# A change to a kernel

A Trainium2 kernel in Tile for eight cores. Each change is traced through the code before it is run; then its result is given, and at the end why.

## The inputs

From the reference program:

~~~python
D_MODEL = 1024
BATCH = 1
SEQ = 1024
DEPTH = 1
POOL_GROUPS = 4
POOL_WINDOWS = (2, 4, 8, 16)
POOL_GROUP_W = 128
POOL_W = POOL_GROUPS * POOL_GROUP_W
POOL_OUT_GROUP_W = D_MODEL // POOL_GROUPS
ATTN_HEADS = 16
HEAD_DIM = 64
ATTN_W = ATTN_HEADS * HEAD_DIM
Q_BLOCK = 128
N_BRANCH = 2
IN_W = POOL_W + 3 * ATTN_W + ATTN_HEADS + N_BRANCH * D_MODEL
PEER_HEADS = 8
N_KEYS = 128
N_EXPERTS = N_KEYS * N_KEYS
PEER_HALF = 128
PEER_KEY_DIM = 2 * PEER_HALF
PEER_TOPK = 16
TOK_CHUNK = 128
N_MOD = 6
EPS = 1e-6
NEG_INF = -1e30
kernel_name = "hybrid_pool_fox_peer_adaln_block"
_drawn_inputs = setup_float32
def setup_float32(seed: int = 0) -> dict:
    key = jax.random.key(0)
    ks = jax.random.split(key, 20)
    nrm = jax.random.normal
    d = D_MODEL
    x = nrm(ks[0], (BATCH, SEQ, d), jnp.float32)
    c = nrm(ks[1], (BATCH, d), jnp.float32)
    w_mod = nrm(ks[2], (DEPTH, d, N_MOD * d), jnp.float32) * (0.5 * d ** -0.5)
    b_mod = nrm(ks[3], (DEPTH, N_MOD * d), jnp.float32) * 0.02
    norm1_g = 1.0 + 0.02 * nrm(ks[4], (DEPTH, d), jnp.float32)
    w_in = nrm(ks[5], (DEPTH, d, IN_W), jnp.float32) * d ** -0.5
    b_f = jax.random.uniform(ks[6], (DEPTH, ATTN_HEADS), jnp.float32, 1.0, 4.0)
    w_pool = nrm(ks[7], (DEPTH, POOL_GROUPS, POOL_GROUP_W, POOL_OUT_GROUP_W), jnp.float32) * POOL_GROUP_W ** -0.5
    pool_scale = 1.0 + 0.02 * nrm(ks[8], (DEPTH, d), jnp.float32)
    w_out = nrm(ks[9], (DEPTH, d, d), jnp.float32) * d ** -0.5
    norm2_g = 1.0 + 0.02 * nrm(ks[10], (DEPTH, d), jnp.float32)
    peer_w_query = nrm(ks[11], (DEPTH, d, PEER_HEADS * PEER_KEY_DIM), jnp.float32) * d ** -0.5
    peer_sub_keys = nrm(ks[12], (DEPTH, PEER_HEADS, 2, N_KEYS, PEER_HALF), jnp.float32) * PEER_HALF ** -0.5
    peer_u = nrm(ks[13], (DEPTH, N_EXPERTS, d), jnp.float32) * d ** -0.5
    peer_v = nrm(ks[14], (DEPTH, N_EXPERTS, d), jnp.float32) * PEER_HEADS ** -0.5
    final_g = 1.0 + 0.02 * nrm(ks[15], (d,), jnp.float32)
    return {"x": x, "c": c, "w_mod": w_mod, "b_mod": b_mod, "norm1_g": norm1_g,
            "w_in": w_in, "b_f": b_f, "w_pool": w_pool, "pool_scale": pool_scale,
            "w_out": w_out, "norm2_g": norm2_g, "peer_w_query": peer_w_query,
            "peer_sub_keys": peer_sub_keys, "peer_u": peer_u, "peer_v": peer_v,
            "final_g": final_g}
def setup_float32(seed=0):
    import zlib
    import numpy as np
    out = dict(_drawn_inputs(seed))
    spreads = {}
    factors = {'norm1_g': 5.014, 'pool_scale': 19.243, 'norm2_g': 31.448, 'final_g': 7.76}
    for name, (base, spread) in spreads.items():
        noise = np.random.default_rng([zlib.crc32(name.encode()), seed]).standard_normal(out[name].shape)
        drawn = base * np.exp(spread * noise) if base else spread * noise
        out[name] = __import__('jax').numpy.asarray(drawn.astype(out[name].dtype))
    for name, factor in factors.items():
        out[name] = (out[name] * factor).astype(out[name].dtype)
    return out
def setup_inputs():
    return {k: jnp.asarray(v).astype(jnp.bfloat16) for k, v in setup_float32(0).items()}
~~~

## The kernel

This version passes the check below. Parts that the changes do not touch are left out, as marked.

~~~python
import numpy as np
import ml_dtypes
import concourse.bass as bass
from concourse import mybir
from concourse.kernels.custom_comms import mesh
ALL = ("core_a", "core_b", "hbm")
G = [list(range(8))]
F32 = mybir.dt.float32
BF = mybir.dt.bfloat16
U32 = mybir.dt.uint32
AF = mybir.ActivationFunctionType
OP = mybir.AluOpType
AX = mybir.AxisListType
# ... lines 14 to 21 stand in the diff
        "peer_u": (None, ALL, None),
        "peer_v": (None, ALL, None),
    }
def _tables():
    bf = ml_dtypes.bfloat16
    ident = np.eye(128, dtype=np.float32).astype(bf)
    tri = np.where(np.arange(128)[None, :] <= np.arange(128)[:, None], 0.0, -1e30).astype(bf)
    iota = np.broadcast_to(np.arange(128, dtype=np.float32), (128, 128)).astype(bf)
    ones = np.ones((128, 128), dtype=bf)
    triu = (np.arange(128)[:, None] <= np.arange(128)[None, :]).astype(np.float32).astype(bf)
    cst = np.concatenate([ident, tri, iota, ones, triu], axis=1)
# ... lines 33 to 44 left out
    return cst, fsel, band
def kernel(tc, ins, outs):
    nc = tc.nc
    V, S, P, T, SY = nc.vector, nc.scalar, nc.gpsimd, nc.tensor, nc.sync
    cst_np, fsel_np, band_np = _tables()
    cst_d = nc.inline_tensor(cst_np, name="cst_tab")
    fsel_d = nc.inline_tensor(fsel_np, name="fsel_tab")
    band_d = nc.inline_tensor(band_np, name="band_tab")
    with tc.sbuf_pool(name="arena", bufs=1) as pool, tc.psum_pool(name="ps", bufs=1) as psp:
        def at(off_k, shape, dt, name, bufs=1):
            return pool.tile(shape, dt, name=name, tag=name, offset=int(off_k * K), bufs=bufs)
        misc = [192 * K]
        def keep(shape, dt, name):
            n = int(np.prod(shape[1:])) * mybir.dt.size(dt)
            o = misc[0]
            misc[0] += (n + 31) // 32 * 32
            return pool.tile(shape, dt, name=name, tag=name, offset=o, bufs=1)
        def psa(shape, dt, name):
            return psp.tile(shape, dt, name=name, tag="a", bufs=4)
        def psb(shape, dt, name):
            return psp.tile(shape, dt, name=name, tag="b", bufs=2)
# ... lines 66 to 89 stand in the diff
        kz = [at(128.5, [128, 1024], BF, "kz0"), at(130.5, [128, 1024], BF, "kz1")]
# ... lines 91 to 183 stand in the diff
            for j in range(8):
                SY.dma_start(out=urs[j][:], in_=ins["peer_u"][0, j * 128:(j + 1) * 128, :])
            SY.dma_start(out=wout[:], in_=ins["w_out"][0].rearrange("(k p) e -> p k e", p=128))
# ... lines 187 to 206 stand in the diff
            t = psa([128, 512], F32, name)
            for k in range(8):
                T.matmul(t[:], lhsT=w[:, k, 0:128], rhs=hA[:, k, hf * 512:(hf + 1) * 512],
                         start=(k == 0), stop=(k == 7))
# ... lines 211 to 246 stand in the diff
                if i:
                    terms = [(0, i, 0), (1, i, 0), (0, i - 1, 1), (1, i - 1, 1)]
                else:
                    terms = [(0, 0, 2), (0, 0, 3), (1, 0, 2)]
                for n, (s_, ti, b) in enumerate(terms):
                    T.matmul(t[:, i % 4, :], lhsT=ut[:, s_, ti, :], rhs=band[:, b, :], start=(n == 0),
                             stop=(n == len(terms) - 1))
            (S.copy if hf else V.tensor_copy)(out=tk(pl, hf), in_=t[:].rearrange("p i t -> p (i t)"))
        fx = keep([128, 2, 8, 2], F32, "fx")
        fe = keep([128, 8, 2], F32, "fe")
# ... lines 257 to 264 stand in the diff
            for a in range(2):
                V.tensor_tensor_scan(out=fx[:, 1, :, a], data0=ones[:, 0:8], data1=fx[:, 0, :, a], initial=0.0,
                                     op0=OP.mult, op1=OP.add)
            V.tensor_tensor(out=fx[:, 1], in0=fx[:, 1], in1=fx[:, 0], op=OP.subtract)
            V.tensor_copy(out=fb[:, 0], in_=fx[:])
            V.tensor_tensor(out=fb[:, 1], in0=fx[:], in1=fb[:, 0], op=OP.subtract)
            for s_ in range(2):
                for a in range(2):
                    c0 = 64 * (1 - a)
                    for c1 in (c0, c0 + 32):
                        li = V.tensor_copy(out=lz[:, s_, :, :, c1], in_=fb[:, s_, :, :, a])
            return li
        def frows():
            fps = psb([128, 1024], F32, "fps")
            for i in range(8):
                for n, (s_, kd) in enumerate(((0, 0), (0, 1), (1, 0), (1, 1))):
                    T.matmul(fps[:, i * 128:(i + 1) * 128], lhsT=lz[:, s_, kd, i, :], rhs=(ones if kd else triu),
                             start=(n == 0), stop=(n == 3))
            fhi = at(172, [128, 1024], BF, "fhi")
            S.copy(out=fhi[:], in_=fps[:])
            V.scalar_tensor_tensor(out=kz[0][64:128], in0=fhi[64:128], scalar=fsel[64:128, 0:1], in1=fps[64:128],
# ... lines 286 to 294 stand in the diff
            T.matmul(t2[:], lhsT=wpool[:], rhs=pl[:, cs], start=True, stop=True)
# ... lines 296 to 310 stand in the diff
        pooling(0)
        pooling(1)
        ysend = at(50, [128, 8, 128], BF, "ysend")
        units = [(i, a) for i in range(7, -1, -1) for a in range(2)]
        pend, ybs = [], {}
        sps_, st_, p_, ptp_, pt_ = {}, {}, {}, {}, {}
        def s_mm(n):
            i, a = units[n]
            L = (i + 1) * 128
            D = L - 128
            sps = sps_[n] = psb([128, 1024], F32, "sps")
            for o in range(0, D, 512):
                w = min(512, D - o)
                T.matmul(sps[:, o:o + w], lhsT=qz[a][:, D:L], rhs=kz[a][:, o:o + w], start=True, stop=True)
            T.matmul(sps[:, D:L], lhsT=qz[a][:, D:L], rhs=kz[a][:, D:L], start=True, stop=False)
            T.matmul(sps[:, D:L], lhsT=ident, rhs=tri, start=False, stop=True)
        def s_max(n):
            L = (units[n][0] + 1) * 128
            st = st_[n] = pool.tile([128, 4], F32, name="st", tag="st", offset=(174 * K), bufs=6)
            V.tensor_reduce(out=st[:, 0:1], in_=sps_[n][:, 0:L], axis=AX.X, op=OP.max, negate=True)
        def s_exp(n):
            L = (units[n][0] + 1) * 128
            p = p_[n] = at(162.25, [128, 1024], BF, "p", bufs=4)
            S.activation(out=p[:, 0:L], in_=sps_[n][:, 0:L], func=AF.Exp, bias=st_[n][:, 0:1],
                         accum_out=st_[n][:, 1:2])
        def s_norm(n):
            L = (units[n][0] + 1) * 128
            st, p = st_[n], p_[n]
            V.reciprocal(out=st[:, 2:3], in_=st[:, 1:2])
            P.tensor_scalar(out=p[:, 0:L], in0=p[:, 0:L], scalar1=st[:, 2:3], scalar2=0.5, op0=OP.mult, op1=OP.mult)
        def p_tr(n):
            i, a = units[n]
            ptp = psa([128, 8, 128], BF, "ptp")
            for j in range(i + 1):
                T.transpose(ptp[:, j, :], p_[n][:, j * 128:(j + 1) * 128], ident)
            pt = pt_[n] = at(154.25, [128, 8, 128], BF, "pt", bufs=3)
            (V.tensor_copy if a else S.copy)(out=pt[:, 0:i + 1, :], in_=ptp[:, 0:i + 1, :])
        def p_v(n):
            i, a = units[n]
            if a == 0:
                ybs[i] = psa([128, 128], F32, "ybp")
            for j in range(i + 1):
                T.matmul(ybs[i][:], lhsT=vz[a][:, j, :], rhs=pt_[n][:, j, :], start=(a == 0 and j == 0),
                         stop=(a == 1 and j == i))
        def y_out(i):
            cs = slice(i * 128, i * 128 + 128)
            yt = at(151.25, [128, 128], F32, "yt", bufs=2)
            V.scalar_tensor_tensor(out=yt[:], in0=tgb[:, cs], scalar=1.0, in1=ybs[i][:], op0=OP.add, op1=OP.mult)
            P.tensor_tensor(out=ysend[:, i, :], in0=yaG[:, cs], in1=yt[:], op=OP.add)
        gz = {}
        def gate_mm(nm, hf, k0):
            if k0 == 0:
                gz[nm] = psa([128, 512], F32, "z" + nm)
            for k in range(k0, k0 + 2):
# ... lines 365 to 371 stand in the diff
        gate("ga", 1)
        E = mybir.EngineType
        N = len(units)
        with tc.manual_schedule(engines={E.PE, E.Activation, E.DVE, E.Pool}):
            for n in range(N + 6):
                if n < N:
                    s_mm(n)
                    s_max(n)
                    s_exp(n)
                if 1 <= n <= N:
                    s_norm(n - 1)
                if n >= 6 and units[n - 6][1] == 1:
                    y_out(units[n - 6][0])
                if n >= 1 and work:
                    work.pop(0)()
                if 3 <= n < N + 3:
                    p_tr(n - 3)
                if 5 <= n < N + 5:
                    p_v(n - 5)
        yrecv = keep([128, 8, 128], BF, "yrecv")
        mesh.tile_mesh_alltoall_device(tc, yrecv[:], ysend[:], replica_groups=G)
        xT = keep([128, 8, 128], BF, "xT")
        xtp = psa([128, 8, 128], BF, "xtp")
        for k in range(8):
            T.transpose(xtp[:, k, :], xt[:, k * 128:(k + 1) * 128], ident)
        S.copy(out=xT[:], in_=xtp[:])
        UT = at(0, [128, 16, 8, 128], BF, "UT")
        skT = at(60, [128, 16, 128], BF, "skT")
        for b in range(2):
            tp = psa([128, 8, 128], BF, "tp")
            for k in range(8):
                T.transpose(tp[:, k, :], skr[:, b * 8 + k, :], ident)
            nc.any.tensor_copy(out=skT[:, b * 8:b * 8 + 8, :], in_=tp[:])
        uev = []
        def utrans(j, eng, big=False):
            ur = urs[j] if j < 8 else at(144, [128, 1024], BF, "ur2", bufs=8)
            if j >= 8:
                SY.dma_start(out=ur[:], in_=ins["peer_u"][0, j * 128:(j + 1) * 128, :])
            tp = (psb if big else psa)([128, 8, 128], BF, "tp")
            for k in range(8):
                T.transpose(tp[:, k, :], ur[:, k * 128:(k + 1) * 128], ident)
            def ev(e):
                {"S": S.copy, "V": V.tensor_copy}[e](out=UT[:, j], in_=tp[:])
            if eng:
                ev(eng)
            else:
                uev.append(ev)
        for j in range(6):
            utrans(j, "SV"[j % 2])
        S.activation(out=warm[:], in_=ysend[:, 0, 0:1], func=AF.Sqrt, scale=0.0, bias=epsT[:])
        x1 = keep([128, 8, 128], F32, "x1")
        sq2 = at(112, [128, 8, 128], BF, "sqn2")
        xg = at(114, [128, 8, 128], F32, "xg")
        for m in range(8):
            t = psa([128, 128], F32, "prj")
            for r in range(8):
                T.matmul(t[:], lhsT=wout[:, r, m * 128:(m + 1) * 128],
                         rhs=yrecv[:, r, :], start=(r == 0), stop=(r == 7))
            V.scalar_tensor_tensor(out=x1[:, m, :], in0=t[:], scalar=gt1[:, m:m + 1], in1=xT[:, m, :],
                                   op0=OP.mult, op1=OP.add)
            S.activation(out=sq2[:, m, :], in_=x1[:, m, :], func=AF.Square)
            P.tensor_scalar(out=xg[:, m, :], in0=x1[:, m, :], scalar1=g2s[:, m:m + 1], scalar2=None, op0=OP.mult)
        ssp = psa([128, 128], F32, "n2ss")
        for k in range(8):
            T.matmul(ssp[:], lhsT=ones, rhs=sq2[:, k, :], start=(k == 0), stop=(k == 7))
        for j in range(6, 12):
            utrans(j, None, big=j in (6, 7))
        rr2 = keep([128, 128], F32, "rr2")
        S.activation(out=rr2[:], in_=ssp[:], func=AF.Sqrt, bias=epsT[:], scale=1.0 / 1024)
        V.reciprocal(out=rr2[:], in_=rr2[:])
        h2T = keep([128, 2, 8, 64], BF, "h2T")
        for kh in range(2):
            ks = slice(4 * kh, 4 * kh + 4)
            V.tensor_tensor(out=xg[:, ks, :], in0=xg[:, ks, :], in1=rr2[:].unsqueeze(1).broadcast_to([128, 4, 128]),
                            op=OP.mult)
        for k in range(8):
            o, i_ = h2T[:, :, k, :], xg[:, k, :].rearrange("p (h t) -> p h t", h=2)
            if k < 4:
                S.activation(out=o, in_=i_, func=AF.Identity, bias=sh2[:, k:k + 1])
            else:
                V.tensor_scalar(out=o, in0=i_, scalar1=sh2[:, k:k + 1], scalar2=None, op0=OP.add)
        for n, f in enumerate(uev):
            f("SV"[n % 2])
        hall = at(64, [128, 8, 2, 8, 64], BF, "hall")
        mesh.tile_mesh_allgather_device(tc, hall[:].rearrange("p r h k t -> p r (h k t)"),
                                        h2T[:].rearrange("p h k t -> p (h k t)"), "R p f -> S p R f",
                                        replica_groups=G)
        qpT = at(56, [128, 16, 128], BF, "qpT")
        sc = at(160, [128, 16, 128], F32, "sc")
        def qmm(b):
            t = psa([128, 4, 128], F32, "qp")
            for m in range(4):
                hp = b * 4 + m
                for k in range(8):
                    T.matmul(t[:, m, :], lhsT=wq[:, k, hp * 128:(hp + 1) * 128], rhs=h2T[:, :, k, :],
                             start=(k == 0), stop=(k == 7))
            S.copy(out=qpT[:, b * 4:b * 4 + 4, :], in_=t[:])
        def smm(b):
            t = psa([128, 4, 128], F32, "scp")
            for m in range(4):
                hp = b * 4 + m
                T.matmul(t[:, m, :], lhsT=qpT[:, hp, :], rhs=skT[:, hp, :], start=True, stop=True)
            S.copy(out=sc[:, b * 4:b * 4 + 4, :], in_=t[:])
        for b in range(4):
            qmm(b)
            if b:
                smm(b - 1)
# ... lines 479 to 481 left out
        ic16 = keep([128, 16, 16], BF, "ic16")
        P.tensor_copy(out=ic16[:], in_=iota[:, 0:16].unsqueeze(2).broadcast_to([128, 16, 16]))
        io8 = at(176, [128, 128, 8], BF, "io8")
        P.tensor_copy(out=io8[:], in_=iota.unsqueeze(2).broadcast_to([128, 128, 8]))
        Vt = at(32, [128, 16, 1024], BF, "Vt")
        for q in range(4):
            SY.dma_start(out=Vt[:, q * 4:q * 4 + 4, :],
                         in_=ins["peer_v"][0, q * 512:(q + 1) * 512, :].rearrange("(j p) d -> p j d", p=128))
# ... lines 490 to 492 left out
        for hp in range(16):
            wk = at(168, [128, 128], F32, "wk", bufs=2)
            V.max(out=v16[:, hp, 0:8], in_=sc[:, hp, :])
            V.max_index(out=i16[:, hp, 0:8], in_max=v16[:, hp, 0:8], in_values=sc[:, hp, :])
            V.match_replace(out=wk[:], in_to_replace=v16[:, hp, 0:8], in_values=sc[:, hp, :], imm_value=NEG)
            V.max(out=v16[:, hp, 8:16], in_=wk[:])
            V.max_index(out=i16[:, hp, 8:16], in_max=v16[:, hp, 8:16], in_values=wk[:])
        ib = at(188, [128, 16, 16], BF, "ib")
        V.tensor_copy(out=ib[:], in_=i16[:])
        ibv = ib[:].rearrange("p (h s) r -> p h s r", s=2)
        ibx = []
        for s_ in range(2):
            t = at(80 + 4 * s_, [128, 8, 16, 16], BF, "ibx%d" % s_)
            S.copy(out=t[:], in_=ibv[:, :, s_, :].unsqueeze(3).broadcast_to([128, 8, 16, 16]))
            ibx.append(t)
# ... lines 508 to 510 left out
        V.tensor_tensor(out=cd[:, :, 0:64].rearrange("p h (a b) -> p h a b", a=8),
                        in0=s1[:, :, 0:8].unsqueeze(3).broadcast_to([128, 8, 8, 8]),
                        in1=s2[:, :, 0:8].unsqueeze(2).broadcast_to([128, 8, 8, 8]), op=OP.add)
        V.tensor_tensor(out=cd[:, :, 64:72], in0=s1[:, :, 0:1].broadcast_to([128, 8, 8]), in1=s2[:, :, 8:16], op=OP.add)
        V.tensor_tensor(out=cd[:, :, 72:80], in0=s2[:, :, 0:1].broadcast_to([128, 8, 8]), in1=s1[:, :, 8:16], op=OP.add)
        gv = at(191, [128, 8, 16], F32, "gv")
        gi = at(191.5, [128, 8, 16], U32, "gi")
        for h in range(8):
            wk = at(169, [128, 80], F32, "wk2", bufs=2)
# ... lines 520 to 525 left out
        V.tensor_tensor(out=gm[:], in0=gv[:], in1=gv[:, :, 0:1].broadcast_to([128, 8, 16]), op=OP.subtract)
        S.activation(out=gm[:], in_=gm[:], func=AF.Exp)
        gs = keep([128, 8], F32, "gs")
        V.tensor_reduce(out=gs[:], in_=gm[:], axis=AX.X, op=OP.add)
        V.reciprocal(out=gs[:], in_=gs[:])
        gb16 = at(166.5, [128, 128], BF, "gb16")
        V.tensor_tensor(out=gb16[:].rearrange("p (h k) -> p h k", h=8), in0=gm[:],
                        in1=gs[:].unsqueeze(2).broadcast_to([128, 8, 16]), op=OP.mult)
        gif = gi[:].rearrange("p h k -> p (h k)")
        aI = at(160.5, [128, 128], U32, "aI")
        V.tensor_single_scalar(out=aI[:], in_=gif, scalar=3, op=OP.logical_shift_right)
        bI = at(161, [128, 128], U32, "bI")
        V.tensor_single_scalar(out=bI[:], in_=gif, scalar=7, op=OP.bitwise_and)
        pos = at(161.5, [128, 128], F32, "pos")
        V.tensor_copy(out=pos[:], in_=gif)
        m0 = at(162, [128, 128], F32, "m0")
        V.tensor_scalar(out=m0[:], in0=pos[:], scalar1=64.0, scalar2=None, op0=OP.is_lt)
        m2 = at(162.5, [128, 128], F32, "m2")
        V.tensor_scalar(out=m2[:], in0=pos[:], scalar1=72.0, scalar2=None, op0=OP.is_ge)
        af = at(163, [128, 128], F32, "af")
        V.tensor_tensor(out=af[:], in0=aI[:], in1=m0[:], op=OP.mult)
        t1 = at(163.5, [128, 128], F32, "t1")
        V.scalar_tensor_tensor(out=t1[:], in0=pos[:], scalar=-64.0, in1=m2[:], op0=OP.add, op1=OP.mult)
        ab = at(164, [128, 128], BF, "ab")
        V.tensor_tensor(out=ab[:], in0=af[:], in1=t1[:], op=OP.add)
        bf_ = at(164.25, [128, 128], F32, "bf_")
        V.tensor_tensor(out=bf_[:], in0=bI[:], in1=m0[:], op=OP.mult)
        V.tensor_tensor(out=m0[:], in0=m0[:], in1=m2[:], op=OP.add)
        V.tensor_scalar(out=m0[:], in0=m0[:], scalar1=-1.0, scalar2=1.0, op0=OP.mult, op1=OP.add)
        V.scalar_tensor_tensor(out=t1[:], in0=pos[:], scalar=-56.0, in1=m0[:], op0=OP.add, op1=OP.mult)
        bb = at(164.75, [128, 128], BF, "bb")
        V.tensor_tensor(out=bb[:], in0=bf_[:], in1=t1[:], op=OP.add)
        rank = []
        for s_, rk in ((0, ab), (1, bb)):
            eq = at(168 + 4 * s_, [128, 8, 16, 16], BF, "eq%d" % s_)
            V.tensor_tensor(out=eq[:],
                            in0=rk[:].rearrange("p (h k) -> p h k", h=8).unsqueeze(2).broadcast_to([128, 8, 16, 16]),
                            in1=ic16[:].unsqueeze(1).broadcast_to([128, 8, 16, 16]), op=OP.is_equal)
            V.tensor_tensor(out=eq[:], in0=eq[:], in1=ibx[s_][:], op=OP.mult)
            for w in (8, 4, 2):
                V.tensor_tensor(out=eq[:, :, 0:w, :], in0=eq[:, :, 0:w, :], in1=eq[:, :, w:2 * w, :], op=OP.add)
            iib = at(166 + 0.25 * s_, [128, 8, 16], BF, "iib%d" % s_)
            V.tensor_tensor(out=iib[:], in0=eq[:, :, 0, :], in1=eq[:, :, 1, :], op=OP.add)
            rank.append(iib)
        trp = psa([128, 3, 128], BF, "trp")
        T.transpose(trp[:, 0, :], rank[0][:].rearrange("p h k -> p (h k)"), ident)
        T.transpose(trp[:, 1, :], rank[1][:].rearrange("p h k -> p (h k)"), ident)
        T.transpose(trp[:, 2, :], gb16[:], ident)
        prT = keep([128, 3, 128], BF, "prT")
        V.tensor_copy(out=prT[:], in_=trp[:])
        wrecv = []
        for hf in range(2):
            ws = at(144 + 16 * hf, [128, 128, 64], BF, "ws%d" % hf)
            for t8 in range(8):
                tk0 = hf * 64 + t8 * 8
                def bc(n):
                    return prT[:, n, tk0:tk0 + 8].unsqueeze(1).broadcast_to([128, 128, 8])
                o2 = at(178, [128, 128, 8], BF, "o2", bufs=2)
                o1 = at(182, [128, 128, 8], BF, "o1", bufs=2)
                V.tensor_tensor(out=o2[:], in0=io8[:], in1=bc(1), op=OP.is_equal)
                V.tensor_tensor(out=o1[:], in0=io8[:], in1=bc(0), op=OP.is_equal)
                V.tensor_tensor(out=o1[:], in0=o1[:], in1=bc(2), op=OP.mult)
                for q2 in range(2):
                    wp = psa([128, 4, 128], F32, "wp")
                    for q in range(4):
                        T.matmul(wp[:, q, :], lhsT=o2[:, :, q2 * 4 + q], rhs=o1[:, :, q2 * 4 + q], start=True, stop=True)
                    dst = ws[:, :, t8 * 8 + q2 * 4:t8 * 8 + q2 * 4 + 4].rearrange("p i t -> p t i")
                    S.copy(out=dst, in_=wp[:])
            wr = at(80 + 16 * hf, [128, 8, 16, 64], BF, "wr%d" % hf)
            mesh.tile_mesh_alltoall_device(tc, wr[:].rearrange("p r j t -> p r (j t)"),
                                           ws[:].rearrange("p (s j) t -> p s (j t)", s=8), replica_groups=G)
            wrecv.append(wr)
        act = at(112, [128, 16, 2, 8, 64], BF, "act")
        for hf in range(2):
            for j in range(16):
                t = psb([128, 8, 64], F32, "g1")
                for k in range(8):
                    T.matmul(t[:], lhsT=UT[:, j, k, :], rhs=hall[:, :, hf, k, :],
                             start=(k == 0), stop=(k == 7))
                S.activation(out=act[:, j, hf], in_=t[:], func=AF.Gelu)
        fg = vecs[:, 16:24]
        def bk(ap, n):
            return ap.unsqueeze(2).broadcast_to([128, 8, n])
        for hf in range(2):
            for j in range(16):
                V.tensor_tensor(out=act[:, j, hf], in0=act[:, j, hf], in1=wrecv[hf][:, :, j, :], op=OP.mult)
        pieces = [(0, 0, 64), (1, 0, 32), (1, 32, 16), (1, 48, 16)]
        def gemm2(pi, hooks={}):
            hf, o, n = pieces[pi]
            rs = at((176, 184, 188, 190)[pi], [128, 8, 8, n], BF, "rs%d" % pi)
            for m in range(8):
                if m in hooks:
                    hooks[m]()
                t = psa([128, 8, n], F32, "g2")
                for j in range(16):
                    T.matmul(t[:], lhsT=Vt[:, j, m * 128:(m + 1) * 128], rhs=act[:, j, hf, :, o:o + n],
                             start=(j == 0), stop=(j == 15))
                S.copy(out=rs[:, :, m, :], in_=t[:])
            ro = at((160, 168, 172, 174)[pi], [128, 8, 8, n], BF, "ro%d" % pi)
            mesh.tile_mesh_alltoall_device(tc, ro[:].rearrange("p r m t -> p r (m t)"),
                                           rs[:].rearrange("p s m t -> p s (m t)"), replica_groups=G)
            return ro
        def final(pi, ro):
# ... lines 629 to 637 left out
            def f0():
                if pi < len(pieces) - 1:
                    V.tensor_reduce(out=x2[:], in_=ro[:].rearrange("p r m t -> p m t r"), axis=AX.X, op=OP.add)
# ... lines 641 to 666 left out
        S.activation(out=warm[:], in_=act[:, 15, 1, 7, 63:64], func=AF.Sqrt, scale=0.0, bias=epsT[:])
# ... lines 668 to 676 left out
~~~

## The check

Each version is built for the chip and then run in the instruction-level simulator with its race detector on. The run must end, and the outputs must be finite and agree with the reference within bounds. A version can fail by a data race, a semaphore race, a deadlock, NaN or inf, wrong values, a read of memory that it has not written, or a refusal by the build. The simulator fills memory that was never written with NaN and refuses most reads of bytes that still belong to an earlier tile. Tile gives a tile its slot at its first write; tiles of one tag take their slots in the order in which the code first writes them, while other ready work may be reordered; a deadlock over slots is found when the kernel is built. The race detector takes semaphore waits and drains, with what follows from them, as order. Queue order serves between TensorE's matmuls and transposes, except in the row-tile case below; on another engine it does not order a compute instruction's write after an earlier compute instruction's read, whatever the distance. It also counts as data races, when nothing orders them, two engines on one PSUM bank and 32-partition quadrant, reads included; two matmuls from different row tiles of one tiling mode into one bank and quadrant; and two Pool instructions in which different Q7 cores both read or both write the same 16 partitions, the cores being counted from each operand's start partition. A wait on an engine's compute instruction covers its earlier compute instructions. Most reads of SBUF or PSUM bytes last written under another tensor's name are refused, padding included.

## Change 1, to the kernel above

~~~diff
--- before.py
+++ after.py
@@ -14,8 +14,8 @@
 K = 1024
 def input_shard_spec():
     return {
-        "w_mod": (None, None, ALL),
-        "b_mod": (None, ALL),
+        "w_mod": (None, ALL, None),
+        "c": (None, ALL),
         "b_f": (None, ALL),
         "w_pool": (None, ("core_a", "core_b"), None, "hbm"),
         "pool_scale": (None, ALL),
@@ -66,24 +66,38 @@
         pid = nc.partition_id()
         epsT = keep([128, 1], F32, "epsT")
         V.memset(epsT[:], 1e-6)
-        cT = keep([128, 8], BF, "cT")
+        cT = keep([128, 1], BF, "cT")
         SY.dma_start(out=cT[:], in_=ins["c"][0, :].rearrange("(p k) -> p k", p=128))
-        wm = at(48, [128, 8, 768], BF, "wm")
-        wmsrc = ins["w_mod"][0].rearrange("(p k) e -> p k e", p=128)
-        for f in range(3):
-            SY.dma_start(out=wm[:, :, f * 256:(f + 1) * 256], in_=wmsrc[:, :, f * 256:(f + 1) * 256])
         cst = keep([128, 640], BF, "cst")
-        S.dma_start(out=cst[:], in_=cst_d[:, :])
         ident, tri, iota = cst[:, 0:128], cst[:, 128:256], cst[:, 256:384]
         ones, triu = cst[:, 384:512], cst[:, 512:640]
-        vraw = at(62, [31, 128], BF, "vraw")
-        for o, nm, n in ((0, "norm1_g", 8), (8, "norm2_g", 8), (24, "pool_scale", 1), (25, "b_mod", 6)):
+        SY.dma_start(out=ident, in_=cst_d[:, 0:128])
+        wm = at(48, [128, 2048], BF, "wm")
+        wm2 = at(20, [128, 4096], BF, "wm2")
+        SY.dma_start(out=wm[:], in_=ins["w_mod"][0, :, 0:2048])
+        wi = ins["w_in"][0].rearrange("(k p) e -> p k e", p=128)
+        wz, wn = {}, {}
+        wn["v"] = at(112, [128, 8, 130], BF, "wnv")
+        wz["v"] = at(99.75, [128, 8, 130], BF, "wzv")
+        for n, nm in enumerate(("q", "k", "u", "ga", "gb")):
+            wn[nm] = at(114.25 + 2 * n, [128, 8, 128], BF, "wn" + nm)
+            wz[nm] = at(102 + 2 * n, [128, 8, 128], BF, "wz" + nm)
+        xa = at(0, [128, 8, 1024], BF, "xa")
+        xsrc = ins["x"][0].rearrange("(i p) d -> p i d", p=128)
+        def xload(*ii):
+            for i in ii:
+                SY.dma_start(out=xa[:, i, :], in_=xsrc[:, i, :])
+        xload(0, 1)
+        SY.dma_start(out=wn["v"][:, :, 0:128], in_=wi[:, :, bass.ds(pid * 128 + 2560, 128)])
+        SY.dma_start(out=wn["v"][:, :, 128:130], in_=wi[:, :, bass.ds(pid * 2 + 3584, 2)])
+        xload(2, 3)
+        vraw = at(62, [73, 128], BF, "vraw")
+        for o, nm, n in ((0, "norm1_g", 8), (8, "norm2_g", 8), (24, "pool_scale", 1), (25, "b_mod", 48)):
             S.dma_start(out=vraw[o:o + n, :], in_=ins[nm][0].rearrange("(k p) -> k p", p=128))
         S.dma_start(out=vraw[16:24, :], in_=ins["final_g"].rearrange("(k p) -> k p", p=128))
-        xa = at(0, [128, 8, 1024], BF, "xa")
-        xsrc = ins["x"][0].rearrange("(i p) d -> p i d", p=128)
-        for i in range(8):
-            SY.dma_start(out=xa[:, i, :], in_=xsrc[:, i, :])
+        S.dma_start(out=cst[:, 128:640], in_=cst_d[:, 128:640])
+        bfT = keep([128, 2], BF, "bfT")
+        S.dma_start(out=bfT[:], in_=ins["b_f"][0:1, :].broadcast_to([128, 2]))
         warm = keep([128, 1], F32, "warm")
         S.activation(out=warm[:], in_=epsT[:], func=AF.Sqrt)
         qz = [at(124.5, [128, 1024], BF, "qz0"), at(126.5, [128, 1024], BF, "qz1")]
@@ -91,93 +105,53 @@
         vz = [at(132.5, [128, 8, 128], BF, "vz0"), at(134.5, [128, 8, 128], BF, "vz1")]
         lz = at(162.25, [128, 2, 2, 8, 128], BF, "lz")
         ut = at(136.5, [128, 2, 8, 128], BF, "ut")
-        P.memset(lz[:], 0.0)
+        wzero = at(188, [128, 512], BF, "wzero")
+        V.memset(wzero[:], 0.0)
+        wps = psb([128, 512], F32, "wps")
+        for _ in range(8):
+            T.matmul(wps[:], lhsT=wzero[:, 0:128], rhs=wzero[:], start=True, stop=True)
         P.memset(vz[0][:, :, 64:128], 0.0)
         P.memset(vz[1][:, :, 0:64], 0.0)
-        mps = psa([128, 8], F32, "mps")
-        for f in range(6):
-            for k in range(8):
-                T.matmul(mps[:, f:f + 1], lhsT=wm[:, k, f * 128:(f + 1) * 128], rhs=cT[:, k:k + 1],
-                         start=(k == 0), stop=(k == 7))
-        wps = psb([128, 512], F32, "wps")
-        for _ in range(8):
-            T.matmul(wps[:], lhsT=ident, rhs=wm[:, 7, 256:768], start=True, stop=True)
-        vps = psa([128, 32], BF, "vps")
-        T.transpose(vps[:, 0:31], vraw[:], ident[0:31, 0:31])
-        vecs = keep([128, 31], F32, "vecs")
-        V.tensor_copy(out=vecs[:], in_=vps[:, 0:31])
-        msend = keep([128, 6], F32, "msend")
-        msi = V.tensor_tensor(out=msend[:], in0=mps[:, 0:6], in1=vecs[:, 25:31], op=OP.add)
+        P.memset(qz[0][64:128], 0.0)
+        P.memset(qz[1][0:64], 0.0)
+        def modpart(w, n, nm):
+            mps = psa([128, n], F32, "mps" + nm)
+            for e in range(n):
+                T.matmul(mps[:, e:e + 1], lhsT=w[:, e * 128:(e + 1) * 128], rhs=cT[:], start=True, stop=True)
+            msend = keep([128, n], F32, "msend" + nm)
+            msi = V.tensor_copy(out=msend[:], in_=mps[:])
+            every = at(145 + int(nm), [128, 8, n], F32, "mev" + nm)
+            mesh.tile_mesh_allgather_device(tc, every[:], msend[:], "R p f -> S p R f", replica_groups=G)
+            return msi, every
         mod = keep([128, 48], F32, "mod")
-        mesh.tile_mesh_allgather_device(tc, mod[:].rearrange("p (r f) -> p r f", r=8), msend[:],
-                                        "R p f -> S p R f", replica_groups=G)
+        vecs = keep([128, 73], F32, "vecs")
+        def modsum(every, e0, n):
+            m = mod[:, e0:e0 + n]
+            V.tensor_reduce(out=m, in_=every[:].rearrange("p r f -> p f r"), axis=AX.X, op=OP.add)
+            V.tensor_tensor(out=m, in0=m, in1=vecs[:, 25 + e0:25 + e0 + n], op=OP.add)
+        msi, every1 = modpart(wm, 16, "1")
         sh1, sc1, gt1 = mod[:, 0:8], mod[:, 8:16], mod[:, 16:24]
         sh2, sc2, gt2 = mod[:, 24:32], mod[:, 32:40], mod[:, 40:48]
-        wi = ins["w_in"][0].rearrange("(k p) e -> p k e", p=128)
-        wz = {}
-        wz["v"] = at(112, [128, 8, 130], BF, "wzv")
-        for n, nm in enumerate(("q", "k", "u", "ga", "gb")):
-            wz[nm] = at(114.25 + 2 * n, [128, 8, 128], BF, "wz" + nm)
         fsel = keep([128, 1], F32, "fsel")
         band = at(145, [128, 4, 128], BF, "band")
-        bfT = keep([128, 2], BF, "bfT")
         wpool = keep([128, 128], BF, "wpool")
         xt = at(60, [128, 1024], BF, "xt")
         skr = at(56, [128, 16, 128], BF, "skr")
         wout = at(176, [128, 8, 1024], BF, "wout")
         wq = at(80, [128, 8, 2048], BF, "wq")
         urs = [pool.tile([128, 1024], BF, name="ur", tag="ur", offset=64 * K, bufs=8) for j in range(8)]
-        ss = keep([128, 8], F32, "ss")
-        rs_ = keep([128, 8], F32, "rs_")
-        dg = at(16, [128, 8, 2, 128], BF, "dg")
-        hA = at(32, [128, 8, 1024], BF, "hA")
-        def xnorm(hf, dve):
-            for i in range(4 * hf, 4 * hf + 4):
-                jk = at(20, [128, 1024], BF, "jk", bufs=2)
-                if i % 4 in dve:
-                    V.scalar_tensor_tensor(out=jk[:], in0=xa[:, i, :], scalar=1.0, in1=xa[:, i, :], op0=OP.mult,
-                                           op1=OP.mult, accum_out=ss[:, i:i + 1])
-                else:
-                    S.activation(out=jk[:], in_=xa[:, i, :], func=AF.Square, accum_out=ss[:, i:i + 1])
-                r1 = rs_[:, i:i + 1]
-                gi_ = S.activation(out=r1, in_=ss[:, i:i + 1], func=AF.Sqrt, bias=epsT[:], scale=1.0 / 1024)
-                V.reciprocal(out=r1, in_=r1)
-                V.tensor_scalar(out=dg[:, i, 0, :], in0=ident, scalar1=r1, scalar2=None, op0=OP.mult)
-                V.scalar_tensor_tensor(out=dg[:, i, 1, :], in0=ident, scalar=r1, in1=dg[:, i, 0, :], op0=OP.mult,
-                                       op1=OP.subtract)
-            return gi_
-        def xtrans(hf):
-            def ev(src, k):
-                o = hA[:, k, hf * 512:(hf + 1) * 512]
-                if k % 2:
-                    return S.activation(out=o, in_=src, func=AF.Identity, scale=g1s[:, k:k + 1], bias=sh1[:, k:k + 1])
-                else:
-                    return V.tensor_scalar(out=o, in0=src, scalar1=g1s[:, k:k + 1], scalar2=sh1[:, k:k + 1],
-                                           op0=OP.mult, op1=OP.add)
-            bk_ = []
-            for k in range(4):
-                bk_.append(psa([128, 512], F32, "xps")[:])
-            for _ in range(2):
-                t = psb([128, 1024], F32, "xps2")
-                bk_ += [t[:, 0:512], t[:, 512:1024]]
-            for i in range(4):
-                for k in range(8):
-                    for s_ in range(2):
-                        T.matmul(bk_[k][:, i * 128:(i + 1) * 128], lhsT=xa[:, 4 * hf + i, k * 128:(k + 1) * 128],
-                                 rhs=dg[:, 4 * hf + i, s_, :], start=(s_ == 0), stop=(s_ == 1))
-            return lambda: [ev(b, k) for k, b in enumerate(bk_)][-2:]
-        gate_i = xnorm(0, (2,))
-        with tc.issue_after(gate_i.ins):
-            SY.dma_start(out=wz["v"][:, :, 0:128], in_=wi[:, :, bass.ds(pid * 128 + 2560, 128)])
-            SY.dma_start(out=wz["v"][:, :, 128:130], in_=wi[:, :, bass.ds(pid * 2 + 3584, 2)])
-            for nm, base in (("q", 512), ("k", 1536)):
-                SY.dma_start(out=wz[nm][:], in_=wi[:, :, bass.ds(pid * 128 + base, 128)])
-            SY.dma_start(out=wz["u"][:], in_=wi[:, :, bass.ds((pid // 2) * 128, 128)])
+        def wload(nm, base):
+            SY.dma_start(out=wn[nm][:], in_=wi[:, :, bass.ds(base, 128)])
+        with tc.issue_after(msi.ins):
+            wload("q", pid * 128 + 512)
+            wload("k", pid * 128 + 1536)
+            xload(4, 5, 6, 7)
+            wload("u", (pid // 2) * 128)
+            SY.dma_start(out=wm2[:], in_=ins["w_mod"][0, :, 2048:6144])
             SY.dma_start(out=fsel[:], in_=fsel_d[:, :])
             SY.dma_start(out=band[:], in_=band_d[bass.ds(pid, 1), :, :, :].rearrange("o p n f -> (o p) n f"))
-            SY.dma_start(out=bfT[:], in_=ins["b_f"][0:1, :].broadcast_to([128, 2]))
-            for nm, base in (("ga", 3600), ("gb", 4624)):
-                SY.dma_start(out=wz[nm][:], in_=wi[:, :, bass.ds(pid * 128 + base, 128)])
+            wload("ga", pid * 128 + 3600)
+            wload("gb", pid * 128 + 4624)
             SY.dma_start(out=wpool[:], in_=ins["w_pool"][0, 0])
             SY.dma_start(out=xt[:], in_=ins["x"][0, bass.ds(pid * 128, 128), :])
             SY.dma_start(out=skr[:], in_=ins["peer_sub_keys"][0].rearrange("h s n c -> n (h s) c"))
@@ -187,20 +161,96 @@
             for c4 in range(4):
                 SY.dma_start(out=wq[:, 2 * c4:2 * c4 + 2, :],
                              in_=ins["peer_w_query"][0, c4 * 256:(c4 + 1) * 256, :].rearrange("(k p) e -> p k e", p=128))
-        ev0 = xtrans(0)
-        P.memset(qz[0][64:128], 0.0)
-        P.memset(qz[1][0:64], 0.0)
+        ss = keep([128, 8], F32, "ss")
+        rs_ = keep([128, 8], F32, "rs_")
+        rsb = keep([128, 2, 8], BF, "rsb")
+        rB = at(28, [128, 1024], F32, "rB")
+        hA = at(32, [128, 8, 1024], BF, "hA")
+        def xtr(i, e):
+            t = psa([128, 8, 128], BF, "xps")
+            for k in range(8):
+                T.transpose(t[:, k, :], xa[:, i, k * 128:(k + 1) * 128], ident)
+            (S.copy if e == "S" else V.tensor_copy)(out=hA[:, :, i * 128:(i + 1) * 128], in_=t[:])
+        def jkt():
+            return at(184, [128, 1024], BF, "jk", bufs=2)
+        def gram(i):
+            t = psa([128, 128], F32, "gram")
+            for k in range(8):
+                h = hA[:, k, i * 128:(i + 1) * 128]
+                T.matmul(t[:], lhsT=h, rhs=h, start=(k == 0), stop=(k == 7))
+            V.scalar_tensor_tensor(out=jkt()[:, 0:128], in0=t[:], scalar=1.0, in1=ident, op0=OP.mult, op1=OP.mult,
+                                   accum_out=ss[:, i:i + 1])
+        def square(i, e):
+            if e == "S":
+                S.activation(out=jkt()[:], in_=xa[:, i, :], func=AF.Square, accum_out=ss[:, i:i + 1])
+            else:
+                V.scalar_tensor_tensor(out=jkt()[:], in0=xa[:, i, :], scalar=1.0, in1=xa[:, i, :], op0=OP.mult,
+                                       op1=OP.mult, accum_out=ss[:, i:i + 1])
+        def rstd(hf):
+            hs = slice(4 * hf, 4 * hf + 4)
+            S.activation(out=rs_[:, hs], in_=ss[:, hs], func=AF.Sqrt, bias=epsT[:], scale=1.0 / 1024)
+            V.reciprocal(out=rs_[:, hs], in_=rs_[:, hs])
+            V.tensor_copy(out=rsb[:, 0, hs], in_=rs_[:, hs])
+            V.tensor_tensor(out=rsb[:, 1, hs], in0=rs_[:, hs], in1=rsb[:, 0, hs], op=OP.subtract)
+        def rbc(hf):
+            t = psa([128, 512], F32, "rbp")
+            for i in range(4):
+                for s_ in range(2):
+                    T.matmul(t[:, i * 128:(i + 1) * 128],
+                             lhsT=rsb[:, s_, 4 * hf + i:4 * hf + i + 1].broadcast_to([128, 128]), rhs=ident,
+                             start=(s_ == 0), stop=(s_ == 1))
+            S.copy(out=rB[:, hf * 512:(hf + 1) * 512], in_=t[:])
+        for i in range(4):
+            xtr(i, "SV"[i % 2])
+            if i:
+                gram(i - 1)
+        vps = psa([128, 74], BF, "vps")
+        T.transpose(vps[:, 0:73], vraw[:], ident[0:73, 0:73])
+        V.tensor_copy(out=vecs[:], in_=vps[:, 0:73])
+        gram(3)
+        rstd(0)
+        modsum(every1, 0, 16)
+        g1s = keep([128, 8], F32, "g1s")
+        V.scalar_tensor_tensor(out=g1s[:], in0=sc1, scalar=1.0, in1=vecs[:, 0:8], op0=OP.add, op1=OP.mult)
+        sh1b = keep([128, 2, 8], BF, "sh1b")
+        V.tensor_copy(out=sh1b[:, 0], in_=sh1)
+        V.tensor_tensor(out=sh1b[:, 1], in0=sh1, in1=sh1b[:, 0], op=OP.subtract)
+        def wscale(nm, eng, k0=0, k1=8):
+            n = wn[nm].shape[2]
+            eng.tensor_tensor(out=wz[nm][:, k0:k1], in0=wn[nm][:, k0:k1],
+                              in1=g1s[:, k0:k1].unsqueeze(2).broadcast_to([128, k1 - k0, n]), op=OP.mult)
+        for k in range(8):
+            if k % 2:
+                S.activation(out=wz["v"][:, k], in_=wn["v"][:, k], func=AF.Copy, scale=g1s[:, k:k + 1])
+            else:
+                V.tensor_scalar(out=wz["v"][:, k], in0=wn["v"][:, k], scalar1=g1s[:, k:k + 1], scalar2=None, op0=OP.mult)
+        wscale("q", P)
+        wscale("k", V)
+        wscale("u", P)
+        wscale("ga", P)
+        wscale("gb", P)
         P.memset(qz[0][64:65], 1.0)
         P.memset(qz[0][96:97], 1.0)
         P.memset(qz[1][0:1], 1.0)
         P.memset(qz[1][32:33], 1.0)
-        g1s = keep([128, 8], F32, "g1s")
-        V.scalar_tensor_tensor(out=g1s[:], in0=sc1, scalar=1.0, in1=vecs[:, 0:8], op0=OP.add, op1=OP.mult)
-        e6, e7 = ev0()
-        with tc.issue_after(e6.ins), tc.issue_after(e7.ins):
-            xnorm(1, (1, 3))
-        g2s = keep([128, 8], F32, "g2s")
-        V.scalar_tensor_tensor(out=g2s[:], in0=sc2, scalar=1.0, in1=vecs[:, 8:16], op0=OP.add, op1=OP.mult)
+        P.memset(lz[:], 0.0)
+        vB = keep([128, 130], F32, "vB")
+        bqp = keep([128, 3], F32, "bqp")
+        def vbias():
+            t = psa([128, 130], F32, "vbp")
+            for k in range(8):
+                for s_ in range(2):
+                    T.matmul(t[:], lhsT=sh1b[:, s_, k:k + 1].broadcast_to([128, 128]), rhs=wn["v"][:, k, :],
+                             start=(k == 0 and s_ == 0), stop=(k == 7 and s_ == 1))
+            V.tensor_copy(out=vB[:], in_=t[:])
+            V.tensor_tensor(out=vB[:, 128:130], in0=vB[:, 128:130], in1=bfT[:], op=OP.add)
+        def cbias(n, nm, c):
+            t = psa([128, 1], F32, "cbp")
+            for k in range(8):
+                for s_ in range(2):
+                    T.matmul(t[:], lhsT=wn[nm][:, k, :], rhs=sh1b[:, s_, k:k + 1],
+                             start=(k == 0 and s_ == 0), stop=(k == 7 and s_ == 1))
+            V.tensor_scalar(out=bqp[:, n:n + 1], in0=t[:], scalar1=c, scalar2=None, op0=OP.mult)
         ps05 = keep([128, 1], F32, "ps05")
         V.tensor_scalar(out=ps05[:], in0=vecs[:, 24:25], scalar1=0.5, scalar2=None, op0=OP.mult)
         def zmm(w, hf, name):
@@ -211,36 +261,43 @@
             return t
         def tk(ap, hf):
             return ap[:, hf * 512:(hf + 1) * 512]
-        zf = keep([128, 8, 2], F32, "zf")
         pl = at(48, [128, 1024], BF, "pl")
         yaG = at(52, [128, 1024], F32, "yaG")
         tgb = at(149.25, [128, 1024], BF, "tgb")
+        zvt = at(176, [128, 8, 130], F32, "zvt")
         def zv(i0, n):
             t = psa([128, 3, 130], F32, "zv")
             for i in range(n):
                 for k in range(8):
                     T.matmul(t[:, i, :], lhsT=hA[:, k, (i0 + i) * 128:(i0 + i + 1) * 128], rhs=wz["v"][:, k, :],
                              start=(k == 0), stop=(k == 7))
-            V.tensor_tensor(out=zf[:, i0:i0 + n, :], in0=t[:, 0:n, 128:130],
-                            in1=bfT[:].unsqueeze(1).broadcast_to([128, n, 2]), op=OP.add)
-            V.tensor_copy(out=vz[0][:, i0:i0 + n, 0:64], in_=t[:, 0:n, 0:64])
-            S.copy(out=vz[1][:, i0:i0 + n, 64:128], in_=t[:, 0:n, 64:128])
+            for i in range(n):
+                V.scalar_tensor_tensor(out=zvt[:, i0 + i, :], in0=t[:, i, :], scalar=rs_[:, i0 + i:i0 + i + 1], in1=vB[:],
+                                       op0=OP.mult, op1=OP.add)
+        def vcopy(hf):
+            hs = slice(4 * hf, 4 * hf + 4)
+            for a in range(2):
+                P.tensor_copy(out=vz[a][:, hs, 64 * a:64 * a + 64], in_=zvt[:, hs, 64 * a:64 * a + 64])
         def zu(hf):
             t = psa([128, 4, 128], F32, "zu")
             for i in range(4):
                 for k in range(8):
                     T.matmul(t[:, i, :], lhsT=hA[:, k, (4 * hf + i) * 128:(4 * hf + i + 1) * 128], rhs=wz["u"][:, k, :],
                              start=(k == 0), stop=(k == 7))
-            S.copy(out=ut[:, 0, 4 * hf:4 * hf + 4, :], in_=t[:])
-            V.tensor_tensor(out=ut[:, 1, 4 * hf:4 * hf + 4, :], in0=t[:], in1=ut[:, 0, 4 * hf:4 * hf + 4, :],
-                            op=OP.subtract)
+            for i in range(4):
+                j = 4 * hf + i
+                S.activation(out=ut[:, 0, j, :], in_=t[:, i, :], func=AF.Copy, scale=rs_[:, j:j + 1])
+                V.scalar_tensor_tensor(out=ut[:, 1, j, :], in0=t[:, i, :], scalar=rs_[:, j:j + 1], in1=ut[:, 0, j, :],
+                                       op0=OP.mult, op1=OP.subtract)
         def zqk(hf):
             t = zmm(wz["q"], hf, "zq")
-            S.activation(out=tk(qz[0][0:64], hf), in_=t[0:64], func=AF.Copy, scale=0.125)
-            S.activation(out=tk(qz[1][64:128], hf), in_=t[64:128], func=AF.Copy, scale=0.125)
+            z = at(16, [128, 512], F32, "zt", bufs=2)
+            V.scalar_tensor_tensor(out=z[:], in0=t[:], scalar=0.125, in1=tk(rB, hf), op0=OP.mult, op1=OP.mult)
+            P.tensor_scalar(out=tk(qz[0][0:64], hf), in0=z[0:64], scalar1=bqp[0:64, 0:1], scalar2=None, op0=OP.add)
+            P.tensor_scalar(out=tk(qz[1][64:128], hf), in0=z[64:128], scalar1=bqp[64:128, 0:1], scalar2=None, op0=OP.add)
             t = zmm(wz["k"], hf, "zk")
-            V.tensor_copy(out=tk(kz[0][0:64], hf), in_=t[0:64])
-            S.copy(out=tk(kz[1][64:128], hf), in_=t[64:128])
+            V.tensor_tensor(out=tk(kz[0][0:64], hf), in0=t[0:64], in1=tk(rB[0:64], hf), op=OP.mult)
+            V.tensor_tensor(out=tk(kz[1][64:128], hf), in0=t[64:128], in1=tk(rB[64:128], hf), op=OP.mult)
         def pooling(hf):
             t = psa([128, 4, 128], F32, "pool")
             for i in range(4 * hf, 4 * hf + 4):
@@ -257,8 +314,9 @@
         zm = keep([128, 8, 2], F32, "zm")
         fb = keep([128, 2, 2, 8, 2], BF, "fb")
         def forget():
-            V.tensor_scalar(out=zm[:], in0=zf[:], scalar1=0.0, scalar2=None, op0=OP.min)
-            V.scalar_tensor_tensor(out=fe[:], in0=zm[:], scalar=2.0, in1=zf[:], op0=OP.mult, op1=OP.subtract)
+            zf = zvt[:, :, 128:130]
+            V.tensor_scalar(out=zm[:], in0=zf, scalar1=0.0, scalar2=None, op0=OP.min)
+            V.scalar_tensor_tensor(out=fe[:], in0=zm[:], scalar=2.0, in1=zf, op0=OP.mult, op1=OP.subtract)
             S.activation(out=fe[:], in_=fe[:], func=AF.Exp)
             S.activation(out=fe[:], in_=fe[:], func=AF.Ln, bias=1.0)
             V.tensor_tensor(out=fx[:, 0], in0=fe[:], in1=zm[:], op=OP.subtract)
@@ -286,9 +344,14 @@
                                    op0=OP.mult, op1=OP.add)
             V.scalar_tensor_tensor(out=kz[1][0:64], in0=fhi[0:64], scalar=fsel[0:64, 0:1], in1=fps[0:64],
                                    op0=OP.mult, op1=OP.add)
+        def gate_out(n, hf, t):
+            z = at(16, [128, 512], F32, "zt", bufs=2)
+            V.tensor_tensor(out=z[:], in0=t[:], in1=tk(rB, hf), op=OP.mult)
+            c = 1 if n == "ga" else 2
+            S.activation(out=tk((yaG if n == "ga" else tgb)[:], hf), in_=z[:], func=AF.Tanh, scale=0.5,
+                         bias=bqp[:, c:c + 1])
         def gate(n, hf):
-            t = zmm(wz[n], hf, "z" + n)
-            S.activation(out=tk((yaG if n == "ga" else tgb)[:], hf), in_=t[:], func=AF.Tanh, scale=0.5)
+            gate_out(n, hf, zmm(wz[n], hf, "z" + n))
         def yap(hf):
             cs = slice(hf * 512, (hf + 1) * 512)
             t2 = psa([128, 512], F32, "yap")
@@ -296,15 +359,30 @@
             t2s = at(141 + 2 * hf, [128, 512], F32, "t2s%d" % hf)
             S.activation(out=t2s[:], in_=t2[:], func=AF.Copy, scale=ps05[:])
             V.scalar_tensor_tensor(out=yaG[:, cs], in0=yaG[:, cs], scalar=1.0, in1=t2s[:], op0=OP.add, op1=OP.mult)
+        vbias()
+        cbias(0, "q", 0.125)
         zv(0, 3)
         zv(3, 1)
+        vcopy(0)
+        rbc(0)
         zqk(0)
-        xtrans(1)()
+        for i in range(4, 8):
+            square(i, "SSVS"[i % 4])
+            xtr(i, "VSVV"[i % 4])
+        rstd(1)
         zv(4, 3)
         zv(7, 1)
+        vcopy(1)
+        rbc(1)
         S.activation(out=warm[:], in_=hA[:, 7, 1023:1024], func=AF.Exp, scale=0.0)
         forget()
         zqk(1)
+        cbias(1, "ga", 0.5)
+        cbias(2, "gb", 0.5)
+        _, every2 = modpart(wm2, 32, "2")
+        modsum(every2, 16, 32)
+        g2s = keep([128, 8], F32, "g2s")
+        V.scalar_tensor_tensor(out=g2s[:], in0=sc2, scalar=1.0, in1=vecs[:, 8:16], op0=OP.add, op1=OP.mult)
         zu(0)
         zu(1)
         frows()
@@ -365,7 +443,7 @@
                 T.matmul(gz[nm][:], lhsT=wz[nm][:, k, 0:128], rhs=hA[:, k, hf * 512:(hf + 1) * 512], start=(k == 0),
                          stop=(k == 7))
             if k0 == 6:
-                S.activation(out=tk((yaG if nm == "ga" else tgb)[:], hf), in_=gz[nm][:], func=AF.Tanh, scale=0.5)
+                gate_out(nm, hf, gz[nm])
         work = [lambda k0=k0: gate_mm("gb", 1, k0) for k0 in range(0, 8, 2)] + [lambda: yap(1)]
         work += [lambda nm=nm, k0=k0: gate_mm(nm, 0, k0) for nm in ("ga", "gb") for k0 in range(0, 8, 2)]
         work.append(lambda: yap(0))
~~~

### Trace

1. The diff, hunk by hunk.
 - Spec: `w_mod` is sharded on rows, `c` is sharded, `b_mod` is whole.
 - Set-up: `cT` [128,1]; `wm` at 48K; `wm2` at 20K; raw weights `wn` at 112K to 124.25K; scaled weights `wz` at 99.75K to 112K; `vraw` [73,128]; `cst` in two DMAs.
 - Modulation: `wzero` at 188K; `modpart` and `modsum`, with gathers at 146K and 147K; `vecs` [128,73].
 - Loads: `with tc.issue_after(msi.ins)` now gates the late loads, with `wout` and `wq` still in it.
 - Norm: `xtr`, `gram`, `square`, `rstd`, `rbc`; `jk` moves to 184K; `rB` at 28K.
 - Projections: `wscale`, `vbias`, `cbias`; `zvt` at 176K; `zt` at 16K; `zv`, `zu`, `zqk`, `gate_out` rewritten.
 - Order of calls, and `gate_mm` calling `gate_out`.

2. Shards. `w_mod` is [1,128,6144] per core and `c` is [1,128], so `"(p k) -> p k"` has k=1. Column e of `mps` is this core's partial for outputs e*128+p. `modsum` reduces over r of [128,8,n] and adds `vecs[:, 25+e0...]`. For e0=0 that is 25 to 40, and for e0=16, n=32 it is 41 to 72, the last of 73 columns. `mod[:, 0:8]` is still `sh1`. This closes.

3. PSUM shapes. The 74-column bf16 `vps` receives a 73-column transpose. The Trainium skill's PSUM page says that an odd count zeroes the half-word after the last element. That is column 73, which is allocated and not read. `mps` groups are single matmuls at separate columns. `xps` is 8*128*2 = 2048 bytes, one bank. `vbp` is 520 bytes. These close.

4. Arithmetic. `gram` sums `h`-transposed times `h` over eight blocks, and the product with `ident` under `accum_out` gives each token's square sum. `rbc` contracts a broadcast rstd column with `ident`, giving rstd along the free axis. `zqk` forms 0.125*t*rstd and adds 0.125 times the shift bias. The key bias is absent: a constant key vector adds the same amount to every score of a query row, and softmax removes it. The gate computes tanh(0.5*z + 0.5*b). The shift is also absent from `u`; whether the band tables cancel a constant depends on `_tables` lines that are left out.

5. Engines. The Pool instructions added are `wscale` on SBUF, `vcopy` from `zvt`, and the two `tensor_scalar` on `z`, all in SBUF. `V.scalar_tensor_tensor` in `zv` and `gram` takes one PSUM tensor. `kz` writes take `t` in PSUM and `rB` in SBUF, at equal start partitions. No illegal operand is seen.

6. Early space. `xa` covers 0 to 16K, `zt` 16 to 20K, `wm2` 20 to 28K, `rB` 28 to 32K, `hA` 32 to 48K, `wm` 48 to 52K, with `pl` and `yaG` written after `wm`. `band` is 145 to 146K, `every` 146 to 146.5K and 147 to 148K, `tgb` from 149.25K. These ranges close: no overlap, or only a later reuse of an earlier tile.

7. Is 99.75K to 112K free for `wz`? `wq = at(80, [128, 8, 2048], BF, "wq")` takes 8*2048*2 = 32768 bytes, 80K to 112K. `wz["v"]` is 2080 bytes from 99.75K and the five others fill 102K to 112K, so all six lie inside `wq`. `wq` is first written by `SY.dma_start(out=wq[:, 2 * c4:2 * c4 + 2, :], ...)` in the gated block. `wz["v"]` is first written later in the code, in the `for k in range(8)` loop after `g1s`. The earlier `at(...)` call for `wz` reserves nothing, because a tile takes its slot at its first write.

8. Can the scheduler put the `wz` writes first? The `wq` DMAs have no data input on chip; their only new condition is the NoSync edge from `msi`, the copy of `mps`. The `wz` writes need `g1s`, which needs `modsum(every1, 0, 16)`, which needs the allgather whose input is that same `msend`. So `wq` becomes ready at `msi` and `wz` a whole collective later. Only the SY issue of about thirty DMAs stands between, and none of the others there waits for the collective.

9. What follows once `wq` holds 80K to 112K? Its last reader is `qmm`: `T.matmul(t[:, m, :], lhsT=wq[:, k, ...], rhs=h2T[:, :, k, :], ...)`. `h2T` comes from `xg`, from `x1`, from `yrecv`, from `ysend`, from attention, from `vz`, `qz` and `kz`, and those from matmuls on `wz["v"]`, `wz["q"]` and `wz["k"]`. So `wz` waits for `wq`'s release, and the release waits for `wz`. That is a cycle.

10. Is there a second instance? `wout = at(176, [128, 8, 1024], BF, "wout")` is 16384 bytes, 176K to 192K. `zvt` is 8*130*4 = 4160 bytes from 176K, and `jk` is two 2K slots at 184K to 188K. `wout` is first written in the same gated block, before `ss = keep(...)`, hence before any `jkt()` or `zvt` write in code order. `wzero` at 188K can delay it only until the eight warm-up matmuls end.

11. Could `jk` win? `gram(0)` needs only `xa[:, 0]`, `ident` and its transposes, so an early `jk` might be placed before `wout`. Each is released after one instruction. `zvt` needs `vB` and `wz["v"]`, both behind the gather, so `wout` is very likely placed before it. `wout` is read only by the `prj` matmuls, together with `yrecv`. `yrecv` needs `vz`, copied out of `zvt` by `vcopy`. The same cycle forms, without `wq`.

12. Does the passing version hold this pattern? There `jk` was at 20K, `wz` at 112K, and `zf` was a `keep` tile, so nothing first written after `wq` or `wout` and needed before their readers lay inside their ranges. The placement is new with this diff.

13. Could it instead show as overwritten weights? That would need Tile to let `wz` overwrite live `wq` bytes. Slots are held until the release, which depends on all accessors, so the writer waits. With the opposite placement, `wz` and `zvt` first, the DMAs would merely wait and the kernel would run; steps 8 and 11 make that unlikely, since it needs every such tile placed ahead of both loads.

14. Forecast. Two independent slot cycles, `wq` against `wz` and `wout` against `zvt`, are expected, and the build finds such cycles before simulation. The dropped shift on `u` ranks below them, as it rests on unseen tables. The version is expected to fail by deadlock.

Verdict before the run: it deadlocks (chance of passing: 13 in 100).

### Result

The version deadlocked.

~~~text
concourse.bass_interp.DeadlockException: Deadlock detected!
Tile vbp_374 (needed by I-375, InstMatmult from kernel.py::243) is waiting for a slot of tag 'a' of pool 'ps' (bufs=4); all of that tag's slots are held by gram_266, gram_287, gram_308, gram_322.
Tile jk_275 (needed by I-276, InstTensorScalarPtr from kernel.py::181) is waiting for a slot of tag 'jk' (without tag= or offset=, a tile's tag is its name) of pool 'arena' (bufs=2); live tiles on the bytes of that tag's free slots: wout_203.
Tile wzq_119 (needed by I-352, InstTensorTensor from kernel.py::220) is waiting for a slot of tag 'wzq' (without tag= or offset=, a tile's tag is its name) of pool 'arena' (bufs=1); live tiles on the bytes of that tag's free slots: wq_204.
Tile wzu_123 (needed by I-354, InstTensorTensor from kernel.py::220) is waiting for a slot of tag 'wzu' (without tag= or offset=, a tile's tag is its name) of pool 'arena' (bufs=1); live tiles on the bytes of that tag's free slots: wq_204.
Tile wzga_125 (needed by I-355, InstTensorTensor from kernel.py::220) is waiting for a slot of tag 'wzga' (without tag= or offset=, a tile's tag is its name) of pool 'arena' (bufs=1); live tiles on the bytes of that tag's free slots: wq_204.
Tile wzgb_127 (needed by I-356, InstTensorTensor from kernel.py::220) is waiting for a slot of tag 'wzgb' (without tag= or offset=, a tile's tag is its name) of pool 'arena' (bufs=1); live tiles on the bytes of that tag's free slots: wq_204.
Tile wzv_117 (needed by I-345, InstActivation from kernel.py::224) is waiting for a slot of tag 'wzv' (without tag= or offset=, a tile's tag is its name) of pool 'arena' (bufs=1); live tiles on the bytes of that tag's free slots: wq_204.
Tile wzk_121 (needed by I-353, InstTensorTensor from kernel.py::220) is waiting for a slot of tag 'wzk' (without tag= or offset=, a tile's tag is its name) of pool 'arena' (bufs=1); live tiles on the bytes of that tag's free slots: wq_204.
[cut]
~~~

## Trying a fix

Steps 7 to 11 found it. `wzv_117` and four other scaled weights wait for `wq_204` at 80K to 112K; `jk_275` waits for `wout_203` at 176K to 192K, so four grams keep `vbp_374` out. `zvt` is not in the printed part of the cut message.

~~~diff
--- before.py
+++ after.py
@@ -158,8 +158,4 @@
             for j in range(8):
                 SY.dma_start(out=urs[j][:], in_=ins["peer_u"][0, j * 128:(j + 1) * 128, :])
-            SY.dma_start(out=wout[:], in_=ins["w_out"][0].rearrange("(k p) e -> p k e", p=128))
-            for c4 in range(4):
-                SY.dma_start(out=wq[:, 2 * c4:2 * c4 + 2, :],
-                             in_=ins["peer_w_query"][0, c4 * 256:(c4 + 1) * 256, :].rearrange("(k p) e -> p k e", p=128))
         ss = keep([128, 8], F32, "ss")
         rs_ = keep([128, 8], F32, "rs_")
@@ -467,4 +463,8 @@
                 if 5 <= n < N + 5:
                     p_v(n - 5)
+        SY.dma_start(out=wout[:], in_=ins["w_out"][0].rearrange("(k p) e -> p k e", p=128))
+        for c4 in range(4):
+            SY.dma_start(out=wq[:, 2 * c4:2 * c4 + 2, :],
+                         in_=ins["peer_w_query"][0, c4 * 256:(c4 + 1) * 256, :].rearrange("(k p) e -> p k e", p=128))
         yrecv = keep([128, 8, 128], BF, "yrecv")
         mesh.tile_mesh_alltoall_device(tc, yrecv[:], ysend[:], replica_groups=G)
~~~

Both loads now follow the first writes and last uses of `wz`, `jk`, `zvt` and `wzero` in the code, so each waits only for earlier work. No tile, byte range or count changes. The remaining risk is a fault that the build's stop hid: the dropped shift on `u` rests on band tables that are left out, and the second gather was never simulated. Those weigh more than a further slot cycle. Chance of passing: 77 in 100.

The patched version passed the check.

The pass confirms that writing both loads later ends the deadlock, and that the values hold without a shift on `u`; the patched version was not run on a chip. "four other scaled weights" is false: five others wait. The patch cures the fault for the check. It gives up the loads' early place: on these bytes `wq` now waits for the last use of `wz`, and `wout` for the last uses of `zvt`, `jk` and `wzero`. `wout` could stand after `pooling(1)`.

## Why change 1 failed

A tile takes its slot at its first write, and a later tile on the same bytes waits until every use of the live one is over. A prefetch must therefore not be first written ahead of a tile on its bytes that its own readers depend on. The check states the first half, and the message shows the second. Before the change, nothing that attention needed and that was first written after the two loads lay in their ranges.

On a chip. The build stops while the instructions are being ordered, so no program exists and nothing reaches a chip.

The trace in hindsight. The forecast was right. Steps 7 to 9 decided it: the `wq` cycle is one of those reported. Steps 10 and 11 found the `wout` range but built its cycle on `zvt`; the message names `jk_275`. Of tiles placed by offset that overlap, Tile keeps the first writes in program order. So step 11's guess that `jk` might be placed before `wout` is false, and the placement that steps 8, 11 and 13 call only unlikely, with `wz` and `zvt` first, was impossible in this code.

Step 8 is unsupported where it puts an edge from `msi` on the `wq` loads: `issue_after` adds edges only for instructions on the engine of `msi`, which is VectorE, and these loads are issued from `SY`. Step 1's words that the block gates the late loads are unsupported for the same reason. The forecast does not need the edge, since the program order of the first writes decides.

Step 11 is false in "needs only `xa[:, 0]`, `ident` and its transposes": `gram` also needs the copies into `hA`, a tag `a` slot and, for its output, a `jk` slot.

Step 4's doubt about the shift missing from `u` rested on left-out tables; the patched version keeps those lines and passes, so its values stay within bounds.

To carry over. When a change moves tiles onto the offsets of a prefetched weight, check whether the weight's first write comes earlier in the order and whether any of its readers depends on those tiles; if both hold, the slots form a cycle. Include short-lived scratch such as `jk`.
